# A change to a kernel

A Trainium2 kernel in raw Bass. Each change is traced through the code before it is run; then its result is given, and at the end why.

## The inputs

From the reference program:

~~~python
D_MODEL = 1024
BATCH = 1
SEQ = 256
DEPTH = 2
N_MEM = 256
MLA_HEADS = 4
MLA_Q_RANK = 256
MLA_KV_RANK = 128
MLA_NOPE_DIM = 64
MLA_ROPE_DIM = 32
MLA_V_DIM = 64
FOX_HEADS = 6
FOX_HEAD_DIM = 64
FOX_GATE_BIAS_MEAN = 3.0
DIL_HEADS = 6
DIL_HEAD_DIM = 64
DILATED_PAIRS = ((128, 1), (512, 4), (2048, 16))
D_MIX = MLA_HEADS * MLA_V_DIM + FOX_HEADS * FOX_HEAD_DIM + DIL_HEADS * DIL_HEAD_DIM
IN_SPLITS = (MLA_Q_RANK, MLA_KV_RANK, MLA_ROPE_DIM,
             3 * FOX_HEADS * FOX_HEAD_DIM, FOX_HEADS,
             3 * DIL_HEADS * DIL_HEAD_DIM)
IN_COLS = sum(IN_SPLITS)
XATTN_HEADS = 4
N_EXPERTS = 16
N_GROUPS = 4
EXPERTS_PER_GROUP = N_EXPERTS // N_GROUPS
TOP_K = 2
D_EXPERT = 256
ROPE_THETA = 10000.0
Q_BLOCK = 128
DIL_BLOCK = 64
NORM_EPS = 1e-5
NEG_INF = -1e30
DEEPNORM_ALPHA = (2 * DEPTH) ** 0.25
DEEPNORM_BETA = (8 * DEPTH) ** -0.25
kernel_name = "hybrid_mla_fox_dilated_moe_deepnorm"
~~~

The reference program's inputs, by name, type and shape:

~~~text
x: float32 [1, 256, 1024]
mem: float32 [1, 256, 1024]
positions: int32 [1, 256]
w_in: float32 [2, 1024, 2726]
b_forget: float32 [2, 6]
mla_q_gain: float32 [2, 256]
mla_kv_gain: float32 [2, 128]
mla_w_uq: float32 [2, 256, 384]
mla_w_ukv: float32 [2, 128, 512]
w_mix_out: float32 [2, 1024, 1024]
ln_mix_g: float32 [2, 1024]
ln_mix_b: float32 [2, 1024]
xattn_w_q: float32 [2, 1024, 1024]
xattn_w_kv: float32 [2, 1024, 2048]
xattn_w_o: float32 [2, 1024, 1024]
ln_mem_g: float32 [2, 1024]
ln_mem_b: float32 [2, 1024]
router_w: float32 [1024, 16]
router_bias: float32 [16]
expert_w_gate: float32 [2, 16, 1024, 256]
expert_w_up: float32 [2, 16, 1024, 256]
expert_w_down: float32 [2, 16, 256, 1024]
ln_ffn_g: float32 [2, 1024]
ln_ffn_b: float32 [2, 1024]
~~~

## The kernel

This version passes the check below. Parts that the changes do not touch are left out, as marked.

~~~python
from contextlib import ExitStack
import numpy as np
import concourse.bass as bass
from concourse import mybir
F32 = mybir.dt.float32
F32R = mybir.dt.float32r
I32 = mybir.dt.int32
ALU = mybir.AluOpType
ACT = mybir.ActivationFunctionType
AX = mybir.AxisListType.X
P = 128
MLA_H, FOX_H, DIL_H, X_H = 4, 6, 6, 4
# ... lines 13 to 19 left out
BIG = 1e30
# ... lines 21 to 23 left out
TURNED, VALUED = 3, 4
class Signal:
    def __init__(self, sem, per, ahead=0):
        self.sem, self.per, self.ahead = sem, per, ahead
    def at(self, layer, count):
        return layer * self.per + (self.ahead + count)
# ... lines 30 to 49 left out
def build(nc, x, mem, positions, w_in, b_forget, mla_q_gain, mla_kv_gain, mla_w_uq, mla_w_ukv, w_mix_out,
          ln_mix_g, ln_mix_b, xattn_w_q, xattn_w_kv, xattn_w_o, ln_mem_g, ln_mem_b, router_w, router_bias,
          expert_w_gate, expert_w_up, expert_w_down, ln_ffn_g, ln_ffn_b, out):
    _, T, DM = x.shape
# ... lines 54 to 58 left out
    HEADS = MLA_H + FOX_H + DIL_H
    c = 0
    cols = {}
    for name, width in (("CQ", QR), ("CKV", KVR), ("KR", ROPE), ("FQ", FOX_H * HD), ("FK", FOX_H * HD),
                        ("FV", FOX_H * HD + FOX_H), ("DQ", DIL_H * HD), ("DK", DIL_H * HD),
# ... lines 64 to 97 left out
    with ExitStack() as ctx:
# ... lines 99 to 118 left out
        causal, _ = sb("causal", [P, 2 * P])
        dilmask, _ = sb("dilmask", [P, 2 * P])
        dilcount, _ = sb("dilcount", [P, 2 * P])
# ... lines 122 to 126 left out
        bforget, _ = sb("bforget", [P, FOX_H])
# ... lines 128 to 132 left out
        mx, _ = sb("mx", [P, HEADS + X_H, TT])
        nmx, _ = sb("nmx", [P, HEADS + X_H, TT])
        sm, _ = sb("sm", [P, HEADS + X_H, TT])
        sm1, _ = sb("sm1", [P, HEADS, TT])
        ri, _ = sb("ri", [P, HEADS + X_H, TT])
# ... lines 138 to 152 left out
        mq, _ = sb("mq", [P, TT, MLA_H, MLA_D])
        q_work = place[0]
        mk, _ = sb("mk", [P, TT, MLA_H, MLA_D])
        mv, _ = sb("mv", [P, TT, MLA_H, HD])
        fq, _ = sb("fq", [P, TT, FOX_H, FOX_D])
        fk, _ = sb("fk", [P, TT, FOX_H, FOX_D])
        fv, _ = sb("fv", [P, TT, FOX_H, HD])
# ... lines 160 to 178 left out
        fz, _ = sb("fz", [P, 4, TT * FOX_H])
# ... lines 180 to 225 left out
        bank = [ctx.enter_context(nc.psum_tensor(f"bank{i}", [P, 512], F32)) for i in range(8)]
        B_QK, B_S, B_PT, B_O = bank[4], bank[5], bank[6], bank[7]
        def sem(name):
            return ctx.enter_context(nc.semaphore(name))
        def signal(name, per, ahead=0):
            return Signal(sem(name), per, ahead)
# ... lines 232 to 266 left out
        job_v = signal("job_v", evac_v[0][-1])
        x_ready = signal("x_ready", 6, 2)
        ln_nmean = signal("ln_nmean", 6)
        ln_sq = signal("ln_sq", 6)
        ln_rstd = signal("ln_rstd", 2)
        ln_var = signal("ln_var", 2)
        ln_std = signal("ln_std", 4)
        ln_inv = signal("ln_inv", 4)
        x_half = signal("x_half", 1)
        tile_done = signal("tile_done", 1)
        tile_added = signal("tile_added", TT)
        half_turned = signal("half_turned", 1)
        end_half = signal("end_half", 1)
        begin_turned = sem("begin_turned")
        ln_scaled = signal("ln_scaled", 6)
        gb_in = signal("gb_in", 96)
        small_in = signal("small_in", 48)
        qk_done = signal("qk_done", HEADS)
# ... lines 285 to 291 stand in the diff
        p_ready = signal("p_ready", 2 * (HEADS + X_H))
        pt_done = signal("pt_done", HEADS + X_H)
        pT_ready = signal("pT_ready", HEADS + X_H)
        acc_read = signal("acc_read", 4)
        o_done = signal("o_done", HEADS + X_H)
        o_hi = signal("o_hi", HEADS // 2 + X_H)
        o_lo = signal("o_lo", HEADS // 2 + X_H)
        rms_step = signal("rms_step", 2)
        fz_v = signal("fz_v", 2)
        fz_a = signal("fz_a", 2)
        aug = signal("aug", 2)
        rope_step = signal("rope_step", 26)
        route = signal("route", 29)
        group_at = 14
        counted_over = signal("counted_over", 3)
        xs_a = signal("xs_a", TT)
        xs_v = signal("xs_v", TT)
        ranked = signal("ranked", 2)
# ... lines 310 to 358 left out
        for l in range(L):
            fill = list(between(l, ("FQ", 2), ("WO1", 0)))
            assert sum(slots[l]) == len(fill)
            k = 0
            turns.append([])
            for n in slots[l]:
                turns[l].append(fill[k:k + n])
# ... lines 366 to 368 left out
        def in_pair(h):
            return MLA_H + FOX_H <= h < HEADS
        def qk_slot(h):
            return (h // 2 + 1) % 2 if in_pair(h) else h % 2
        def probs_of(h):
            if h < HEADS:
                return probs[:, (h % 3) * 3 * P:(h % 3 + 1) * 3 * P]
            return probs[:, (h % 2) * 4 * P:(h % 2 + 1) * 4 * P]
        def turned_of(h):
            if h < HEADS:
                return probs[:, (9 + h % 2 * 3) * P:(12 + h % 2 * 3) * P]
            return probs[:, (8 + h % 2 * 4) * P:(12 + h % 2 * 4) * P]
        def free_turns(h):
            return h - 2 if h < HEADS else max(h - 1, HEADS)
        def score_bank(h):
            return B_QK if (in_pair(h) or h >= HEADS) and (h - HEADS) % 2 else B_S
# ... lines 385 to 392 left out
        def _(sp):
# ... lines 394 to 396 left out
            def load(i):
                sp.wait_ge(lo_ready, lo_at(i - RAW))
                for dst, src in pieces_of(i):
                    sp.dma_start(dst, src).then_inc(raw_in[i % RAW], 16)
            def pieces_of(i):
# ... lines 402 to 422 left out
                src, c0 = {"MK0": (xattn_w_kv, 0), "MK1": (xattn_w_kv, 512), "ME1": (xattn_w_kv, 512), "MV0": (xattn_w_kv, 1024),
# ... lines 424 to 426 left out
                return [(row.rearrange("p (k n) -> p k n", k=2), feat(src[l])[:, 2 * j:2 * j + 2, c0:c0 + 512])]
# ... lines 428 to 446 left out
        def split_hi(act, i):
# ... lines 448 to 451 left out
            nc.scalar.activation(halves_of(i)[0][:, 0:w], raw[:, i % RAW, 0:w], ACT.Copy).then_inc(hi_ready, 1)
# ... lines 453 to 462 left out
        def _(pool):
            nc.gpsimd.memset(ident[:, :], 0.0).then_inc(ident_in, 1)
            pool.wait_ge(ident_in, 1)
            nc.gpsimd.affine_select(out=ident[:, :], in_=ident[:, :], compare_op=ALU.not_equal, fill=1.0, base=0,
# ... lines 467 to 470 left out
            def small(l):
                pool.dma_start(gains[:, 0:QR], mla_q_gain[l].rearrange("(a n) -> a n", a=1).to_broadcast([P, QR]))\
                    .then_inc(small_in.sem, 16)
                pool.dma_start(gains[:, QR:QR + KVR],
                               mla_kv_gain[l].rearrange("(a n) -> a n", a=1).to_broadcast([P, KVR]))\
                    .then_inc(small_in.sem, 16)
                pool.dma_start(bforget[:, :], b_forget[l].rearrange("(a n) -> a n", a=1).to_broadcast([P, FOX_H]))\
                    .then_inc(small_in.sem, 16)
            small(0)
            pool.dma_start(rbias[:, :], router_bias.rearrange("(a n) -> a n", a=1).to_broadcast([P, NE])).then_inc(bias_in, 16)
            nc.gpsimd.memset(causal[:, :], 0.0).then_inc(const_pool, 1)
            nc.gpsimd.memset(upto_f[:, :], 1.0).then_inc(const_pool, 1)
            nc.gpsimd.memset(ones_f[:, :], 1.0).then_inc(const_pool, 1)
            nc.gpsimd.memset(mhalf[:, :], -0.5).then_inc(const_pool, 1)
            nc.gpsimd.memset(nmean[:, :], -1.0 / DM).then_inc(const_pool, 1)
            nc.gpsimd.memset(eps[:, :], EPS).then_inc(const_pool, 1)
            nc.gpsimd.iota(iota[:, :], pattern=[[1, P]], base=1, channel_multiplier=0,
                           allow_small_or_imprecise_dtypes=True).then_inc(const_pool, 1)
# ... lines 489 to 495 stand in the diff
            nc.gpsimd.iota(order[:, :, :], pattern=[[1, EPG], [-1, EPG]], base=0, channel_multiplier=0,
                           allow_small_or_imprecise_dtypes=True).then_inc(const_pool, 1)
            nc.gpsimd.iota(desc4[:, :], pattern=[[0, TT], [-1, NG]], base=NG, channel_multiplier=0,
                           allow_small_or_imprecise_dtypes=True).then_inc(const_pool, 1)
            pool.wait_ge(const_pool, 44)
            def dilated_masks():
                steps = [44]
                def step(ins):
                    ins.then_inc(const_pool, 1)
                    steps[0] += 1
                    pool.wait_ge(const_pool, steps[0])
                pool.wait_ge(strides, 2)
                o0, o1, o2 = offf[:, 0, :], offf[:, 1, :], offf[:, 2, :]
                step(nc.gpsimd.tensor_copy(o0, offs[:, :]))
                step(nc.gpsimd.tensor_scalar(o1, o0, 1023.5, None, ALU.is_gt))
                for k, (window, d) in enumerate(DIL):
                    if k == 0:
                        step(nc.gpsimd.tensor_scalar(o2, o0, 1024.5 + window, None, ALU.is_lt))
                        step(nc.gpsimd.tensor_tensor(dilcount[:, :], o1, o2, ALU.mult))
                        continue
                    step(nc.gpsimd.tensor_copy(o2, offs2[:, k - 1, :]))
                    step(nc.gpsimd.tensor_scalar(o2, o2, 0.0, None, ALU.is_equal))
                    step(nc.gpsimd.tensor_tensor(o2, o2, o1, ALU.mult))
# ... lines 519 to 525 stand in the diff
                s_ = sinb[:, :, 0:32:step].unsqueeze(2).to_broadcast(shape)
                x1, x2 = src[:, :, :, 0:half], src[:, :, :, half:2 * half]
                n = TT * n_heads * half
                t = [rot[:, i, j, 0:n].rearrange("p (t h d) -> p t h d", t=TT, h=n_heads) for i in range(2) for j in range(2)]
                if n0:
                    pool.wait_ge(rope_step.sem, rope_step.at(l, n0))
                nc.gpsimd.tensor_tensor(t[0], x1, c_, ALU.mult).then_inc(rope_step.sem, 1)
                nc.gpsimd.tensor_tensor(t[1], x2, s_, ALU.mult).then_inc(rope_step.sem, 1)
                nc.gpsimd.tensor_tensor(t[2], x1, s_, ALU.mult).then_inc(rope_step.sem, 1)
                nc.gpsimd.tensor_tensor(t[3], x2, c_, ALU.mult).then_inc(rope_step.sem, 1)
                pool.wait_ge(rope_step.sem, rope_step.at(l, n0 + 4))
                nc.gpsimd.tensor_tensor(dst[:, :, :, 0:half], t[0], t[1], ALU.subtract).then_inc(rope_step.sem, 1)
                nc.gpsimd.tensor_tensor(dst[:, :, :, half:2 * half], t[2], t[3], ALU.add).then_inc(rope_step.sem, 1)
            def norm(l, n, g_dram, b_dram):
                pool.wait_ge(x_ready.sem, x_ready.at(l, 2 * n))
                pool.nop().then_inc(paused_p, 1)
                for r, d in enumerate((g_dram, b_dram)):
                    pool.dma_start(gb[:, r, :], d[l].rearrange("(a n) -> a n", a=1).to_broadcast([P, DM]))\
                        .then_inc(gb_in.sem, 16)
            def deviation(l):
                for t in range(TT):
# ... lines 547 to 549 left out
                    nc.gpsimd.tensor_scalar(st[:, k, 2:3], st[:, k, 2:3], 1.0 / DM, EPS, ALU.mult, ALU.add)\
# ... lines 551 to 555 left out
            for l in range(L):
# ... lines 557 to 564 left out
                nc.gpsimd.tensor_scalar(sq, sq, 1.0, EPS, ALU.mult, ALU.add).then_inc(rms_step.sem, 1)
# ... lines 566 to 573 left out
                rotate(l, mq[:, :, :, HD:HD + ROPE], mq[:, :, :, HD:HD + ROPE], MLA_H, 16, 2, 6)
                for t in range(TT):
                    nc.gpsimd.tensor_copy(mk[:, t, :, HD:HD + ROPE],
                                          kf[:, t, 0:ROPE].unsqueeze(1).to_broadcast([P, MLA_H, ROPE]))\
# ... lines 578 to 599 left out
        def _(act):
# ... lines 601 to 604 left out
            def turn_memory():
                for n in range(4):
                    act.wait_ge(mem_done, n + 1)
                    t, h = n // 2, n % 2
                    nc.scalar.activation(memT_hi[:, 4 * h:4 * h + 4, t * P:(t + 1) * P],
                                         bank[4 + n][:, :].rearrange("p (k m) -> p k m", k=4), ACT.Copy).then_inc(mem_a, 1)
            def wait_job(l, name):
                act.wait_ge(*job_done(l, name))
            def turn_x(l, name, t):
                wait_job(l, name)
                for h, b in enumerate(banks(l, name)):
                    nc.scalar.activation(xT_hi[:, 4 * h:4 * h + 4, t * P:(t + 1) * P],
                                         b[:, :].rearrange("p (k m) -> p k m", k=4), ACT.Copy).then_inc(job_a.sem, 1)
            def turn_later(l):
                for h, b in enumerate(banks(l, "XT1")):
                    if h == 0:
                        act.wait_ge(begin_turned, l)
                    else:
                        wait_job(l, "XT1")
                    nc.scalar.activation(xT_hi[:, 4 * h:4 * h + 4, P:2 * P],
                                         b[:, :].rearrange("p (k m) -> p k m", k=4), ACT.Copy).then_inc(job_a.sem, 1)
            def keep_tokens(l, t):
                act.wait_ge(x_ready.sem, x_ready.at(l, TT + t + 1))
                nc.scalar.activation(xs_hi[:, t, :], xs[:, t, :], ACT.Copy).then_inc(xs_a.sem, 1)
            def copy_job(l, name, dst, w):
                wait_job(l, name)
                for t, b in enumerate(banks(l, name)):
                    nc.scalar.activation(dst(t), w(b), ACT.Copy).then_inc(job_a.sem, 1)
            def heads_of(b, n, d):
                return b[:, 0:n * d].rearrange("p (h d) -> p h d", h=n)
            def evac_qk(l, h):
                n = 2 if in_pair(h) else 1
                act.wait_ge(qk_done.sem, qk_done.at(l, h + n))
                if h >= 2:
# ... lines 639 to 652 stand in the diff
                    total = {} if MLA_H + FOX_H <= h < HEADS else {"accum_out": sm[:, h, t:t + 1]}
                    nc.scalar.activation(probs_of(h)[:, sl], src, ACT.Exp, bias=nmx[:, h, t:t + 1], scale=scale, **total)\
                        .then_inc(e_ready.sem, 1)
            def evac_o(l, h):
                if h < HEADS:
                    n = h // 2
                    act.wait_ge(o_done.sem, o_done.at(l, h + 1))
                    nc.scalar.activation(mixT_hi[:, n, :], B_O[:, 0:T], ACT.Copy).then_inc(o_hi.sem, 1)
                else:
                    n = h - HEADS
                    act.wait_ge(o_done.sem, o_done.at(l, h + 1))
                    nc.scalar.activation(mixT_hi[:, 2 * n:2 * n + 2, :],
                                         value_bank(h)[:, :].rearrange("p (c t) -> p c t", c=2), ACT.Copy)\
                        .then_inc(o_hi.sem, 1)
            def keys(l, name, c0):
                wait_job(l, name)
                for u, b in enumerate(banks(l, name)):
                    nc.scalar.activation(kTx[:, c0 + 2 * u:c0 + 2 * u + 2, :], b[:, :].rearrange("p (c t) -> p c t", c=2),
                                         ACT.Copy).then_inc(job_a.sem, 1)
            def queries(l, name, c0):
                wait_job(l, name)
                for u, b in enumerate(banks(l, name)):
                    nc.scalar.activation(qTx[:, c0 + 2 * u:c0 + 2 * u + 2, :], b[:, :].rearrange("p (c t) -> p c t", c=2),
                                         ACT.Copy).then_inc(job_a.sem, 1)
# ... lines 677 to 683 left out
            def deviation(l, n, t):
                k = 2 * n + t
                act.wait_ge(ln_sq.sem, ln_sq.at(l, k + 1))
                nc.scalar.activation(st[:, k, 3:4], st[:, k, 2:3], ACT.Sqrt, scale=1.0 / DM, bias=eps[:, 0:1])\
                    .then_inc(ln_std.sem, 1)
            def ahead(func, at):
                nc.scalar.activation(st[:, 7, at:at + 1], mhalf[:, 1:2], func, scale=-1.0).then_inc(warmed, 1)
# ... lines 691 to 693 left out
            def aT_of(l, e, par):
                act.wait_ge(at_done.sem, at_done.at(l, e + 1))
                nc.scalar.activation(aT_hi[:, par, :, :], bank[2 + par][:, 0:2 * P].rearrange("p (c t) -> p c t", c=2),
                                     ACT.Copy).then_inc(aT_a.sem, 1)
            def y_of(l, g):
                act.wait_ge(split_free, free_at(index[l, f"D{EPG * g + EPG - 1}", 1]))
                for h in range(2):
                    nc.scalar.activation(y_hi[:, g, 512 * h:512 * h + 512], bank[4 + h][:, :], ACT.Copy).then_inc(y_a.sem, 1)
# ... lines 702 to 712 left out
            for l in range(L):
# ... lines 714 to 727 left out
                for t, b in enumerate(banks(l, "A")):
                    for g, (c0, n) in enumerate(((0, QR), (QR, KVR))):
                        nc.scalar.activation(junk[:, t * 512 + c0:t * 512 + c0 + n], b[:, c0:c0 + n], ACT.Square,
                                             scale=float(n) ** -0.5, accum_out=sm1[:, g, t:t + 1]).then_inc(job_a.sem, 1)
                    nc.scalar.activation(kf[:, t, :], b[:, QR + KVR:A_W], ACT.Copy).then_inc(job_a.sem, 1)
                for i in range(first + 8, first + 12):
                    split_hi(act, i)
                copy_job(l, "FV", lambda t: fv[:, t, :, 0:HD], lambda b: heads_of(b, FOX_H, HD))
                act.wait_ge(fz_v.sem, fz_v.at(l, 1))
                nc.scalar.activation(fz[:, 2, :], fz[:, 1, :], ACT.Exp, scale=-1.0).then_inc(fz_a.sem, 1)
                act.wait_ge(fz_a.sem, fz_a.at(l, 1))
                nc.scalar.activation(fz[:, 3, :], fz[:, 2, :], ACT.Ln, bias=1.0).then_inc(fz_a.sem, 1)
                for i in range(first + 12, first + 14):
                    split_hi(act, i)
                wait_job(l, "LT")
                for t, b in enumerate(banks(l, "LT")):
                    nc.scalar.activation(latT_hi[:, :, t * P:(t + 1) * P],
                                         b[:, 0:3 * P].rearrange("p (k m) -> p k m", k=3), ACT.Copy).then_inc(job_a.sem, 1)
                for i in range(first + 14, first + 17):
                    split_hi(act, i)
                copy_job(l, "UQ", lambda t: mq[:, t, :, :], lambda b: heads_of(b, MLA_H, MLA_D))
                for i in range(first + 17, first + 19):
                    split_hi(act, i)
                if l:
                    act.wait_ge(split_free, free_at(index[l, "UKV", 0]))
                    nc.scalar.activation(kTx[:, 0:2, :], kept[:, :, :], ACT.Copy).then_inc(keys_moved.sem, 1)
                    keys(l, "ME1", 4)
                nc.scalar.activation(st[:, 7, 1:2], mhalf[:, 0:1], ACT.Exp).then_inc(warmed, 1)
                for i in turns[l][1]:
                    split_hi(act, i)
# ... lines 758 to 763 stand in the diff
                        copy_job(l, "DQ", lambda t: dq[:, t, :, :], lambda b: heads_of(b, DIL_H, HD))
                    if index[l, "DK", 3] in turns[l][s]:
                        copy_job(l, "DK", lambda t: dk[:, t, :, :], lambda b: heads_of(b, DIL_H, HD))
                    if l and index[l, "MH1", 1] in turns[l][s]:
                        wait_job(l, "MH1")
                        for u in range(2):
                            nc.scalar.activation(kTx[:, 2 + u, :], banks(l, "MH1")[0][:, u * T:(u + 1) * T], ACT.Copy)\
                                .then_inc(job_a.sem, 1)
                    if l == 0 and index[l, "MK0", 3] in turns[l][s]:
                        keys(l, "MK0", 0)
                    if l == 0 and index[l, "MK1", 3] in turns[l][s]:
                        keys(l, "MK1", 4)
                    if s < HEADS and not (in_pair(s) and s % 2):
                        evac_qk(l, s)
                    for i in ahead_of[l][s]:
                        split_hi(act, i)
                    for h in scored(s):
                        exps(l, h)
# ... lines 782 to 824 left out
                for h, b in enumerate(banks(l, "XT1c")):
# ... lines 826 to 829 left out
                    nc.scalar.activation(xT_hi[:, 4 * h:4 * h + 4, P:2 * P],
                                         b[:, :].rearrange("p (k m) -> p k m", k=4), ACT.Copy).then_inc(job_a.sem, 1)
                split_hi(act, u)
                wait_job(l, "RT")
                nc.scalar.activation(rt[:, 0::15, :].rearrange("p a (t e) -> p t a e", t=TT),
                                     banks(l, "RT")[0][:, 0:2 * TT * NE].rearrange("p (t a e) -> p t a e", t=TT, a=2),
                                     ACT.Exp, scale=-1.0).then_inc(job_a.sem, 1)
                keep_tokens(l, 1)
                nc.scalar.activation(st[:, 7, 0:1], mhalf[:, 0:1], ACT.Silu).then_inc(warmed, 1)
                if l + 1 < L:
                    wait_job(l + 1, "MH0")
                    nc.scalar.activation(kept[:, :, :], bank[7][:, :].rearrange("p (c t) -> p c t", c=2), ACT.Copy)\
# ... lines 842 to 844 left out
                for f in range(KC):
                    act.wait_ge(xg_done.sem, xg_done.at(l, f + 1))
                    nc.scalar.activation(xg_hi[:, f, :, :].rearrange("p g s -> p (g s)"), bank[XG_BANKS[f]][:, :],
                                         ACT.Copy).then_inc(xg_a.sem, 1)
# ... lines 849 to 853 left out
                for k in range(2):
                    nc.scalar.activation(selT[:, 2 * k:2 * k + 2, :], bank[6 + k][:, :].rearrange("p (g t) -> p g t", g=2),
                                         ACT.Copy).then_inc(selT_a.sem, 1)
# ... lines 857 to 883 left out
        def _(dve):
# ... lines 885 to 890 left out
            def make_angles():
# ... lines 892 to 901 left out
                for t in range(TT):
                    then(nc.vector.tensor_scalar(ang[:, 0, t * 32:(t + 1) * 32], freq[:, t, :], st[:, 6, t:t + 1], None, ALU.mult))
                then(nc.vector.tensor_scalar(a[1], a[0], 1.0 / TWO_PI, MAGIC, ALU.mult, ALU.add))
                then(nc.vector.tensor_scalar(a[1], a[1], MAGIC, None, ALU.subtract))
                for cc in (C1, C2, C3):
                    then(nc.vector.scalar_tensor_tensor(a[0], a[1], -cc, a[0], ALU.mult, ALU.add))
                then(nc.vector.tensor_scalar(a[6], a[0], PI_LO, -PI_LO, ALU.min, ALU.max))
                then(nc.vector.tensor_scalar(a[2], a[0], float(np.pi / 2), None, ALU.add))
                then(nc.vector.tensor_scalar(a[3], a[2], float(np.pi), -TWO_PI, ALU.is_gt, ALU.mult))
                then(nc.vector.tensor_tensor(a[2], a[2], a[3], ALU.add))
# ... lines 912 to 935 left out
                dve.wait_ge(job_a.sem, job_a.at(l, evac_a[l][job[name]] - 1 + h))
                hi = xT_hi[:, 4 * h:4 * h + 4, t * P:(t + 1) * P]
                nc.vector.tensor_tensor(xT_lo[:, 4 * h:4 * h + 4, t * P:(t + 1) * P],
                                        banks(l, name)[h][:, :].rearrange("p (k m) -> p k m", k=4), hi.bitcast(F32), ALU.subtract)\
                    .then_inc(job_v.sem, 1)
            def copy_job(l, name, dst, w):
                wait_job(l, name)
                for t, b in enumerate(banks(l, name)):
                    nc.vector.tensor_copy(dst(t), w(b)).then_inc(job_v.sem, 1)
            def heads_of(b, n_, d):
                return b[:, 0:n_ * d].rearrange("p (h d) -> p h d", h=n_)
            def softmax_max(l, h):
                dve.wait_ge(s_done.sem, s_done.at(l, h + 1))
                if h < HEADS:
                    if h >= 3:
                        dve.wait_ge(pt_done.sem, pt_done.at(l, free_turns(h)))
                    dve.nop().then_inc(paused_v, 1)
                    mask = dilmask if h >= MLA_H + FOX_H else causal
# ... lines 954 to 963 stand in the diff
                    dve.wait_ge(s_masked.sem, s_masked.at(l, HEADS + h + 1))
                    nc.vector.tensor_scalar(nmx[:, h, :], mx[:, h, :], -1.0 / 16.0, None, ALU.mult)\
                        .then_inc(nmx_ready.sem, 1)
            def softmax_norm(l, h):
                dve.wait_ge(e_ready.sem, e_ready.at(l, 2 * h + 2))
                if MLA_H + FOX_H <= h < HEADS:
                    dve.nop().then_inc(paused_v, 1)
                    k = h - MLA_H - FOX_H
                    for t in range(TT):
                        sl = slice(0, P) if t == 0 else slice(P, 3 * P)
                        nc.vector.tensor_tensor_reduce(probs_of(h)[:, sl], probs_of(h)[:, sl], dilcount[:, P - P * t:2 * P], 1.0, 0.0,
                                                       ALU.mult, ALU.add, sm[:, h, t:t + 1]).then_inc(counted.sem, 1)
                    dve.wait_ge(counted.sem, counted.at(l, 2 * k + 2))
                nc.vector.reciprocal(ri[:, h, :], sm[:, h, :]).then_inc(ri_ready.sem, 1)
                dve.wait_ge(ri_ready.sem, ri_ready.at(l, h + 1))
                for t in range(TT):
                    sl = (slice(0, P) if t == 0 else slice(P, 3 * P)) if h < HEADS else slice(t * T, (t + 1) * T)
                    nc.vector.tensor_scalar(probs_of(h)[:, sl], probs_of(h)[:, sl], ri[:, h, t:t + 1], None, ALU.mult)\
                        .then_inc(p_ready.sem, 1)
            def evac_pT(l, h):
                dve.wait_ge(pt_done.sem, pt_done.at(l, h + 1))
                if h == 1:
                    dve.wait_ge(keys_moved.sem, keys_moved.at(l, 0))
                if h >= 2:
                    dve.wait_ge(o_done.sem, o_done.at(l, HEADS if h == HEADS + 1 else h - 1))
                w = 3 * P if h < HEADS else 4 * P
                nc.vector.tensor_copy(turned_of(h), B_PT[:, 0:w]).then_inc(pT_ready.sem, 1)
# ... lines 991 to 1000 left out
            def add(l, n_, t, h, product, signal_):
                half = xs[:, t, 512 * h:512 * h + 512]
                nc.vector.scalar_tensor_tensor(half, half, ALPHA, product, ALU.mult, ALU.add,
                                               accum_out=st[:, 2 * n_ + t, 2 * h:2 * h + 1]).then_inc(signal_.sem, 1)
            def mean(l, n_, t):
                k = 2 * n_ + t
                nc.vector.tensor_scalar(st[:, k, 1:2], st[:, k, 0:1], st[:, k, 2:3], -1.0 / DM, ALU.add, ALU.mult)\
# ... lines 1008 to 1010 left out
            def add_first(l, n_, name):
                wait_job(l, name)
                for t, b in enumerate(banks(l, name)):
                    add(l, n_, t, 0, b[:, :], job_v)
            def add_tile(l, t):
                add(l, 1, t, 1, banks(l, "XO1")[t][:, :], tile_added)
                dve.wait_ge(tile_added.sem, tile_added.at(l, t + 1))
                mean(l, 1, t)
            def add_second(l, n_, name):
                wait_job(l, name)
                for t, b in enumerate(banks(l, name)):
                    add(l, n_, t, 1, b[:, :], job_v)
                    dve.wait_ge(job_v.sem, job_v.at(l, evac_v[l][job[name]] - 1 + t))
                    mean(l, n_, t)
            def add_experts(l, t):
                dve.wait_ge(summed.sem, summed.at(l, t + 1))
                for h in range(2):
                    add(l, 2, t, h, bank[2 * t + h][:, :], acc_read)
                dve.wait_ge(acc_read.sem, acc_read.at(l, 2 * t + 2))
                mean(l, 2, t)
            def scale(l, n_, t):
# ... lines 1032 to 1034 left out
                nc.vector.scalar_tensor_tensor(scaled_of(n_)[:, t, :], xs[:, t, :], st[:, k, 1:2], gb[:, 0, :],
                                               ALU.add, ALU.mult).then_inc(ln_scaled.sem, 1)
            def norm_part(l, n_, t, c, signal_):
                k = 2 * n_ + t
                nc.vector.scalar_tensor_tensor(xs[:, t, c], scaled_of(n_)[:, t, c], st[:, k, 3:4], gb[:, 1, c],
                                               ALU.mult, ALU.add).then_inc(signal_.sem, 1)
# ... lines 1041 to 1066 left out
                def step(*together):
                    for ins in together:
                        ins.then_inc(route.sem, 1)
                        q[0] += 1
                    dve.wait_ge(route.sem, route.at(l, q[0]))
                return step
            def router_groups(l):
# ... lines 1074 to 1076 left out
                step(nc.vector.tensor_tensor(R[0], R[0], R[15], ALU.mult))
                step(nc.vector.tensor_scalar(R[1], R[0], 1.0, None, ALU.add))
                step(nc.vector.reciprocal(R[2], R[1]))
                step(nc.vector.tensor_tensor(by_tile(R[3], NE), by_tile(R[2], NE),
                                             rbias[:, :].unsqueeze(1).to_broadcast([P, TT, NE]), ALU.add))
# ... lines 1082 to 1085 left out
                step(nc.vector.tensor_tensor(more, first, second, ALU.max),
                     nc.vector.tensor_tensor(both, first, second, ALU.add))
                step(nc.vector.tensor_tensor(across, more[:, :, 0], more[:, :, 1], ALU.add),
# ... lines 1089 to 1093 left out
                step(nc.vector.tensor_tensor(G4(R[10]), G4(R[10]), desc4[:, :], ALU.mult))
# ... lines 1095 to 1097 left out
            def place_tokens(l, t):
                step = stepper(l)
                dve.wait_ge(ranked.sem, ranked.at(l, t + 1))
                step(nc.vector.tensor_tensor(posg[:, t, :], bank[4 + t][:, 0:NG], ing[:, t * NG:(t + 1) * NG], ALU.mult))
# ... lines 1102 to 1110 left out
            def router_first(l):
                step = stepper(l)
                chosen = by_tile(ing, NG).unsqueeze(3).to_broadcast(GRID)
                for src, masked, kept in ((R[3], R[11], R[13]), (R[2], R[12], R[14])):
                    step(nc.vector.tensor_tensor(grid(masked), grid(src), chosen, ALU.mult))
                    step(nc.vector.tensor_reduce(by_tile(kept, EPG), grid(masked).rearrange("p t g i -> p t i g"), AX, ALU.add))
            def router_gates(l):
# ... lines 1118 to 1122 left out
                step(nc.vector.tensor_tensor(grid(tied), grid(tied), earlier[:, :, :].unsqueeze(1).to_broadcast(GRID), ALU.mult))
                step(nc.vector.tensor_tensor(over_, over_, tied, ALU.add))
                step(nc.vector.tensor_reduce(by_tile(rank, EPG), grid(over_), AX, ALU.add))
                step(nc.vector.scalar_tensor_tensor(G4(R[7]), rank, 1.5, G4(R[14]), ALU.is_lt, ALU.mult))
                step(nc.vector.tensor_reduce(R[9][:, 0:TT], by_tile(R[7], EPG), AX, ALU.add))
                step(nc.vector.reciprocal(R[9][:, TT:2 * TT], R[9][:, 0:TT]))
                step(nc.vector.tensor_tensor(g4[:, :, :], by_tile(R[7], EPG),
                                             R[9][:, TT:2 * TT].unsqueeze(2).to_broadcast([P, TT, EPG]), ALU.mult))
# ... lines 1131 to 1134 left out
            def full_group(l):
                dve.wait_ge(counted_over.sem, counted_over.at(l, 1))
                nc.vector.scalar_tensor_tensor(fl[:, NG:2 * NG], iota[:, 0:NG], -1.0, fl[:, 0:NG], ALU.add, ALU.mult).then_inc(counted_over.sem, 1)
                dve.wait_ge(counted_over.sem, counted_over.at(l, 2))
                nc.vector.tensor_reduce(fl[:, 2 * NG:2 * NG + 2], fl[:, 0:2 * NG].rearrange("p (a g) -> p a g", a=2),
                                        AX, ALU.add).then_inc(counted_over.sem, 1)
                dve.wait_ge(counted_over.sem, counted_over.at(l, 3))
                nc.vector.tensor_copy(flag[0:1, 0:2], fl[0:1, 2 * NG:2 * NG + 2]).then_inc(flag_ready.sem, 3)
            def act_of(l, e, par):
                dve.wait_ge(silu_ready.sem, silu_ready.at(l, e + 1))
                nc.vector.scalar_tensor_tensor(act_a[:, par, :], silu[:, par, :], gs[:, e:e + 1],
                                               bank[par][:, DE:2 * DE], ALU.mult, ALU.mult).then_inc(a_ready.sem, 1)
# ... lines 1147 to 1157 left out
            def further_tokens(l):
                nc.vector.tensor_reduce(pos1[:, :], posg[:, :, :], AX, ALU.max).then_inc(ov_picked.sem, 1)
                dve.wait_ge(ov_picked.sem, ov_picked.at(l, 1))
                for t in range(TT):
                    nc.vector.tensor_scalar(ov_sel[:, t, :], iota[:, :], float(P), pos1[:, t:t + 1], ALU.add, ALU.is_equal)\
# ... lines 1163 to 1172 left out
                with dve.Fori(0, EPG) as e:
                    dve.wait_ge(ov_silu.sem, ov_silu.at(l, e + 1))
                    nc.vector.scalar_tensor_tensor(act_a[:, 0, :], silu[:, 0, :], ov_gs[:, bass.ds(e, 1)],
                                                   bank[6][:, DE:2 * DE], ALU.mult, ALU.mult).then_inc(ov_act.sem, 1)
# ... lines 1177 to 1181 left out
                    for h in range(2):
                        c = slice(512 * h, 512 * h + 512)
                        nc.vector.tensor_tensor(ov_y[:, c], ov_y[:, c], bank[4 + h][:, :], ALU.add).then_inc(ov_y_in.sem, 1)
# ... lines 1185 to 1195 left out
            for l in range(L):
# ... lines 1197 to 1215 left out
                for t, b in enumerate(banks(l, "A")):
                    for g_, (c0, w) in enumerate(((0, QR), (QR, KVR))):
                        nc.vector.scalar_tensor_tensor(lat[:, t, c0:c0 + w], b[:, c0:c0 + w], sm1[:, 2 + g_, t:t + 1],
                                                       gains[:, c0:c0 + w], ALU.mult, ALU.mult).then_inc(job_v.sem, 1)
                for i in range(first + 8, first + 12):
                    split_lo(dve, i)
                for t, b in enumerate(banks(l, "FV")):
                    dve.wait_ge(job_a.sem, job_a.at(l, evac_a[l][job["FV"]] - 1 + t))
                    nc.vector.tensor_tensor(fz[:, 0, t * FOX_H:(t + 1) * FOX_H], b[:, FOX_H * HD:FOX_H * HD + FOX_H],
                                            bforget[:, :], ALU.add).then_inc(job_v.sem, 1)
                dve.wait_ge(job_v.sem, job_v.at(l, evac_v[l][job["FV"]]))
                nc.vector.scalar_tensor_tensor(fz[:, 1, :], fz[:, 0, :], -1.0, fz[:, 0, :], ALU.mult, ALU.max).then_inc(fz_v.sem, 1)
# ... lines 1228 to 1232 left out
                copy_job(l, "FK", lambda t: fk[:, t, :, 0:HD], lambda b: heads_of(b, FOX_H, HD))
                for t, b in enumerate(banks(l, "LT")):
# ... lines 1235 to 1238 left out
                        .then_inc(job_v.sem, 1)
                    f = b[:, 3 * P:3 * P + FOX_H].unsqueeze(2)
                    nc.vector.tensor_scalar(fq[:, t, :, HD:HD + 1], f, float(HD) ** 0.5, None, ALU.mult)\
                        .then_inc(job_v.sem, 1)
                    nc.vector.tensor_scalar(fk[:, t, :, HD + 1:HD + 2], f, -float(HD) ** 0.5, None, ALU.mult)\
                        .then_inc(job_v.sem, 1)
                for i in range(first + 14, first + 18):
                    split_lo(dve, i)
                wait_job(l, "UKV")
                for t, b in enumerate(banks(l, "UKV")):
                    kv = b[:, :].rearrange("p (h d) -> p h d", h=MLA_H)
                    nc.vector.tensor_copy(mk[:, t, :, 0:HD], kv[:, :, 0:HD]).then_inc(job_v.sem, 1)
                    nc.vector.tensor_copy(mv[:, t, :, :], kv[:, :, HD:2 * HD]).then_inc(job_v.sem, 1)
                split_lo(dve, first + 18)
                for i in turns[l][1]:
                    split_lo(dve, i)
                for s in range(HEADS + VALUED):
                    if index[l, "DV", 3] in turns[l][s]:
# ... lines 1257 to 1268 stand in the diff
                        if l == 0 and s == VALUED + 1:
                            dve.wait_ge(const_pool, 57)
                        evac_o(l, s - VALUED)
                for i in range(index[l, "WO1", 1], index[l, "XQ0", 0]):
                    split_lo(dve, i)
                    if i == index[l, "WO1", 1]:
                        add_first(l, 0, "WO0")
                    if i == index[l, "MV1", 1]:
                        add_second(l, 0, "WO1")
                        scale(l, 0, 0)
                        scale(l, 0, 1)
                norm_x(l, 0, 0)
                norm_x(l, 0, 1)
                for i in range(index[l, "XQ0", 0], index[l, "XQ0", 2]):
                    split_lo(dve, i)
                turn_x(l, "XT0b", 0)
                turn_x(l, "XT1b", 1)
                copy_job(l, "MV1", lambda t: vx[:, t, 512:1024], lambda b: b[:, :])
# ... lines 1287 to 1290 left out
                softmax_norm(l, HEADS)
                evac_pT(l, HEADS)
                softmax_max(l, HEADS + 1)
                split_lo(dve, index[l, "XO0", 1])
                softmax_norm(l, HEADS + 1)
                evac_pT(l, HEADS + 1)
# ... lines 1297 to 1301 left out
                softmax_norm(l, HEADS + 2)
                softmax_max(l, HEADS + 3)
                evac_pT(l, HEADS + 2)
                softmax_norm(l, HEADS + 3)
                split_lo(dve, index[l, "XO1", 0])
                evac_pT(l, HEADS + 3)
# ... lines 1308 to 1317 left out
                scale(l, 1, 0)
# ... lines 1319 to 1326 left out
                scale(l, 1, 1)
# ... lines 1328 to 1382 left out
                scale(l, 2, 0)
                add_experts(l, 1)
                norm_x(l, 2, 0)
                scale(l, 2, 1)
                norm_halves(l, 2, 1, end_half)
        @block.tensor
        def _(pe):
# ... lines 1390 to 1509 left out
            def head_qk(l, h):
# ... lines 1511 to 1513 left out
                if h == MLA_H:
# ... lines 1515 to 1517 left out
                if h == MLA_H + FOX_H:
# ... lines 1519 to 1521 left out
                q, k, g = ((mq, mk, h) if h < MLA_H else (fq, fk, h - MLA_H) if h < MLA_H + FOX_H else
                           (dq, dk, h - MLA_H - FOX_H))
                d = MLA_D if h < MLA_H else FOX_D if h < MLA_H + FOX_H else DIL_D
                if in_pair(h):
                    if in_pair(h - 1):
                        pe.wait_ge(s_masked.sem, s_masked.at(l, 2 * h))
# ... lines 1528 to 1537 left out
            def head_scores(l, h):
                if in_pair(h):
                    pe.wait_ge(qkT_ready.sem, qkT_ready.at(l, h + 2))
                    pe.wait_ge(s_masked.sem, s_masked.at(l, 2 * h))
                    for q, k in ((slice(0, P), slice(0, P)), (slice(P, T), slice(P, 3 * P))):
                        for i in range(2):
                            v = qkT[i * DIL_D:(i + 1) * DIL_D, qk_slot(h), :]
                            ins = nc.tensor.matmul(score_bank(h + i)[:, k], v[:, q], v[:, T:T + k.stop - k.start],
                                                   start=True, stop=True)
                    ins.then_inc(s_done.sem, 2)
                elif h < HEADS:
                    pe.wait_ge(qkT_ready.sem, qkT_ready.at(l, h + 1))
                    if h:
                        pe.wait_ge(s_masked.sem, s_masked.at(l, 2 * h))
                    d = MLA_D if h < MLA_H else FOX_D if h < MLA_H + FOX_H else DIL_D
# ... lines 1553 to 1556 left out
                else:
# ... lines 1558 to 1562 left out
                    o = score_bank(h)
# ... lines 1564 to 1568 left out
            def head_turn(l, h):
                pe.wait_ge(p_ready.sem, p_ready.at(l, 2 * h + 2))
                if h:
                    pe.wait_ge(pT_ready.sem, pT_ready.at(l, h))
                elif l:
                    ready(l, "ME1")
                pr = probs_of(h)
                if h < HEADS:
                    for k in range(3):
                        ins = nc.tensor.transpose(B_PT[:, k * P:(k + 1) * P], pr[:, k * P:(k + 1) * P], ident[:, :])
                else:
                    for t in range(TT):
                        for c_ in range(2):
                            ins = nc.tensor.transpose(B_PT[:, c_ * T + t * P:c_ * T + (t + 1) * P],
                                                      pr[:, t * T + c_ * P:t * T + (c_ + 1) * P], ident[:, :])
                ins.then_inc(pt_done.sem, 1)
            def head_values(l, h):
                pe.wait_ge(pT_ready.sem, pT_ready.at(l, h + 1))
                if h == MLA_H + 1:
                    ready(l, "FV")
                if h == MLA_H + FOX_H + 1:
                    ready(l, "DV")
                if h < HEADS:
                    if h > 1:
                        pe.wait_ge(o_lo.sem, o_lo.at(l, h // 2))
                    v, g = ((mv, h) if h < MLA_H else (fv, h - MLA_H) if h < MLA_H + FOX_H else
                            (dv, h - MLA_H - FOX_H))
                    for t, q0 in enumerate((0, P)):
                        for k in range(2):
                            ins = nc.tensor.matmul(B_O[k * HD:(k + 1) * HD, q0:T], v[:, t, g - 1 + k, :],
                                                   turned_of(h - 1 + k)[:, t * T:t * P + T], start=t == 0, stop=t == 1)
                    ins.then_inc(o_done.sem, 2)
                else:
                    g = h - HEADS
                    pe.wait_ge(o_lo.sem, o_lo.at(l, HEADS // 2 + max(g - 1, 0)))
                    for dblk in range(2):
                        for c_ in range(2):
                            f = 2 * g + dblk
                            ins = nc.tensor.matmul(value_bank(h)[:, dblk * T:(dblk + 1) * T], vx[:, c_, f * P:(f + 1) * P],
                                                   turned_of(h)[:, c_ * T:(c_ + 1) * T], start=c_ == 0, stop=c_ == 1)
                    ins.then_inc(o_done.sem, 1)
# ... lines 1610 to 1745 left out
            for l in range(L):
# ... lines 1747 to 1788 left out
                for t, b in enumerate(banks(l, "LT")):
# ... lines 1790 to 1793 left out
                    o = b[:, 3 * P:3 * P + FOX_H]
# ... lines 1795 to 1803 left out
                rows(l, "UQ", 0, latT, MLA_H * MLA_D, chunks=2)
                rows(l, "UKV", 0, tuple(v[:, 2:3, :] for v in latT), 512, chunks=1, per=1)
                for s in range(HEADS + VALUED):
# ... lines 1807 to 1810 left out
                    if TURNED <= s < HEADS + TURNED:
                        head_turn(l, s - TURNED)
# ... lines 1813 to 1938 left out
~~~

## The check

Each version is built for the chip and then run in the instruction-level simulator with its race detector on. The run must end, and the outputs must be finite and agree with the reference within bounds. A version can fail by a data race, a semaphore race, a deadlock, NaN or inf, wrong values, a read of memory that it has not written, or a refusal by the build. The simulator fills memory that was never written with NaN and refuses most reads of bytes that still belong to an earlier tile.

## Change 1, to the kernel above

~~~diff
--- before.py
+++ after.py
@@ -285,7 +285,7 @@
         qkT_ready = signal("qkT_ready", HEADS)
         s_done = signal("s_done", HEADS + X_H)
         s_masked = signal("s_masked", 2 * HEADS + X_H)
-        nmx_ready = signal("nmx_ready", HEADS + X_H)
+        nmx_ready = signal("nmx_ready", X_H)
         e_ready = signal("e_ready", 2 * (HEADS + X_H))
         counted = signal("counted", 2 * DIL_H)
         ri_ready = signal("ri_ready", HEADS + X_H)
@@ -489,7 +489,7 @@
             pool.wait_ge(const_pool, 39)
             nc.gpsimd.affine_select(out=upto_f[:, :], in_=upto_f[:, :], compare_op=ALU.is_ge, fill=0.0, base=0,
                                     pattern=[[1, P]], channel_multiplier=-1).then_inc(const_pool, 1)
-            nc.gpsimd.affine_select(out=causal[:, :], in_=causal[:, :], compare_op=ALU.is_ge, fill=-BIG,
+            nc.gpsimd.affine_select(out=causal[:, :], in_=causal[:, :], compare_op=ALU.is_ge, fill=BIG,
                                     base=P, pattern=[[-1, 2 * P]], channel_multiplier=1).then_inc(const_pool, 1)
             nc.gpsimd.iota(offs[:, :], pattern=[[-1, 2 * P]], base=1024 + P, channel_multiplier=1)\
                 .then_inc(const_pool, 1)
@@ -519,7 +519,7 @@
                     if window < T:
                         raise NotImplementedError
                     step(nc.gpsimd.tensor_tensor(dilcount[:, :], dilcount[:, :], o2, ALU.add))
-                step(nc.gpsimd.tensor_scalar(dilmask[:, :], dilcount[:, :], 0.5, -BIG, ALU.is_lt, ALU.mult))
+                step(nc.gpsimd.tensor_scalar(dilmask[:, :], dilcount[:, :], 0.5, BIG, ALU.is_lt, ALU.mult))
             def rotate(l, dst, src, n_heads, half, step, n0):
                 shape = [P, TT, n_heads, half]
                 c_ = cosb[:, :, 0:32:step].unsqueeze(2).to_broadcast(shape)
@@ -639,14 +639,20 @@
                     act.wait_ge(s_done.sem, s_done.at(l, h - 1))
                 d = MLA_D if h < MLA_H else FOX_D if h < MLA_H + FOX_H else 2 * DIL_D
                 nc.scalar.activation(qkT[0:d, qk_slot(h), :], B_QK[0:d, :], ACT.Copy).then_inc(qkT_ready.sem, n)
+            def evac_pT(l, h):
+                act.wait_ge(pt_done.sem, pt_done.at(l, h + 1))
+                act.wait_ge(o_done.sem, o_done.at(l, h - 1))
+                nc.scalar.activation(turned_of(h), B_PT[:, 0:3 * P], ACT.Copy).then_inc(pT_ready.sem, 1)
             def exps(l, h):
-                act.wait_ge(nmx_ready.sem, nmx_ready.at(l, h + 1))
+                if h >= HEADS:
+                    act.wait_ge(nmx_ready.sem, nmx_ready.at(l, h - HEADS + 1))
                 if h >= 3:
                     act.wait_ge(pt_done.sem, pt_done.at(l, free_turns(h)))
                 for t in range(TT):
                     if h < HEADS:
+                        act.wait_ge(s_masked.sem, s_masked.at(l, 2 * h + t + 1))
                         sl = slice(0, P) if t == 0 else slice(P, 3 * P)
-                        src, scale = probs_of(h)[:, sl], 1.0
+                        src, scale = probs_of(h)[:, sl], -1.0
                     else:
                         sl = slice(t * T, (t + 1) * T)
                         src, scale = score_bank(h)[:, sl], 1.0 / 16.0
@@ -758,6 +764,8 @@
                 for s in range(HEADS + VALUED):
                     if s >= VALUED and (s - VALUED) % 2 == 1:
                         evac_o(l, s - VALUED)
+                    if MLA_H + FOX_H + TURNED <= s < HEADS + TURNED:
+                        evac_pT(l, s - TURNED)
                     if index[l, "FQ", 3] in turns[l][s]:
                         copy_job(l, "FQ", lambda t: fq[:, t, :, 0:HD], lambda b: heads_of(b, FOX_H, HD))
                     if index[l, "DQ", 3] in turns[l][s]:
@@ -954,10 +962,8 @@
                     scale = float(MLA_D if h < MLA_H else HD) ** -0.5
                     for t in range(TT):
                         sl = slice(0, P) if t == 0 else slice(P, 3 * P)
-                        nc.vector.tensor_tensor_reduce(probs_of(h)[:, sl], score_bank(h)[:, sl], mask[:, P - P * t:2 * P], scale, -3e38,
-                                                       ALU.add, ALU.max, mx[:, h, t:t + 1]).then_inc(s_masked.sem, 1)
-                    dve.wait_ge(s_masked.sem, s_masked.at(l, 2 * h + 2))
-                    nc.vector.tensor_scalar(nmx[:, h, :], mx[:, h, :], -1.0, None, ALU.mult).then_inc(nmx_ready.sem, 1)
+                        nc.vector.tensor_tensor_reduce(probs_of(h)[:, sl], score_bank(h)[:, sl], mask[:, P - P * t:2 * P], -scale, 3e38,
+                                                       ALU.add, ALU.min, nmx[:, h, t:t + 1]).then_inc(s_masked.sem, 1)
                 else:
                     nc.vector.tensor_reduce(mx[:, h, :], score_bank(h)[:, :].rearrange("p (t n) -> p t n", t=TT), AX, ALU.max)\
                         .then_inc(s_masked.sem, 1)
@@ -1257,12 +1263,12 @@
                         copy_job(l, "DV", lambda t: dv[:, t, :, :], lambda b: heads_of(b, DIL_H, HD))
                     if index[l, "MV0", 3] in turns[l][s]:
                         copy_job(l, "MV0", lambda t: vx[:, t, 0:512], lambda b: b[:, :])
+                    if 2 <= s < HEADS + 2:
+                        softmax_norm(l, s - 2)
                     for h in scored(s):
                         softmax_max(l, h)
-                    if TURNED <= s < HEADS + TURNED:
+                    if TURNED <= s < MLA_H + FOX_H + TURNED:
                         evac_pT(l, s - TURNED)
-                    if 2 <= s < HEADS + 2:
-                        softmax_norm(l, s - 2)
                     for i in ahead_of[l][s]:
                         split_lo(dve, i)
                     if s >= VALUED and (s - VALUED) % 2 == 1:
~~~

### Trace

1. Hunks in order.
   - `nmx_ready` per-layer count: HEADS + X_H = 20 becomes X_H = 4.
   - `causal` fill: -BIG becomes BIG.
   - `dilmask`: multiplied by BIG instead of -BIG.
   - ScalarE: new `evac_pT` (B_PT = bank 6 into `turned_of`, increments `pT_ready`). `exps` waits on `nmx_ready` only for h >= 16 and on `s_masked` for h < 16; scale is -1.0.
   - ScalarE loop: `evac_pT(l, s - TURNED)` for s = 13..18, heads 10..15.
   - VectorE `softmax_max`: scale -scale, seed 3e38, `ALU.min`, accumulator into `nmx`. The `s_masked` wait and the negation are removed.
   - VectorE loop: `softmax_norm(s - 2)` moves to the front; `evac_pT` stays for s = 3..12, heads 0..9.

2. `nmx_ready` counts. The only printed increment left is in the else branch of `softmax_max`, once for each of h = 16..19, so 4 per layer. The waits are `nmx_ready.at(l, h - HEADS + 1)` = 4l + 1..4l + 4. The totals agree.

3. `s_masked` counts. Heads 0..15 give 2 each and the X heads 1 each: 36 = 2*HEADS + X_H. Head 0 waits for 1 then 2, head 7 for 15 then 16, head 15 for 31 then 32. The retained X wait is HEADS + h + 1 = 33 for h = 16. All increments come from VectorE, whose queue is strict FIFO by the Trainium skill's PSUM page, so each count names one instruction.

4. Removed VectorE wait. It protected the read of `mx` by the negation, and that reader is gone too. The accumulator now lands in `nmx[:, h, t:t + 1]`, and ScalarE reads that word after the increment attached to the same instruction. Is the second tile still being written while ScalarE exponentiates the first? Yes, but columns 0..127 and 128..383 are disjoint, and so are the two `nmx` words. PE still waits for 2h before reusing score banks.

5. Sign algebra. If the instruction forms in0*scale + in1, an allowed entry becomes -scale*score and a masked one about 1e30; `min` gives -max. The activation then computes exp(-probs + nmx) = exp(scale*score - max), and masked entries give exp(-1e30), zero. Every causal row keeps its diagonal entry, so the minimum is finite. Both masks flip together.

6. Does the scale instead multiply the sum? Then (score + 1e30)*(-scale) is hugely negative on masked entries, `min` would select them, and probability would go to masked keys: finite and wrong. The earlier -BIG worked under either reading. The other call uses scale 1.0 and `ALU.mult`, which does not separate them, and the Trainium skill does not say. This stays open as the main value risk. Flipping both masks alongside the negative scale fits the first reading.

7. New ScalarE copy. It reads PSUM and writes SBUF, 384 columns within one bank; ScalarE may read PSUM, and this file already copies PSUM with `ACT.Copy` into matmul operands. Next `head_turn(h + 1)` waits `pT_ready` h + 1 before rewriting B_PT, so no bank collision arises between transpose and copy.

8. `turned_of` reuse. Head 10 uses columns 9P..12P, last used by head 8. Head 8's values are read in `head_values(9)`, which raises `o_done` from 8 to 10; ScalarE waits `o_done` 9, satisfied only at 10. Head 11 waits 10, covering head 9. Head 15 waits 14, and `head_values(13)` has ended. The X successors on VectorE wait 15 and 16, both met only after heads 14 and 15 are consumed.

9. Two engines now increment `pT_ready`: can the increments swap? VectorE's head 9 makes the count 10. ScalarE's head 10 waits `pt_done` 11, and `head_turn(10)` waits `pT_ready` 10. At the other end ScalarE's head 15 makes 16, and `head_turn(16)` waits for 16 before VectorE's head 16 can copy. PE orders each handover, so no wait can be met by a different mixture.

10. Deadlock around the new ScalarE block. At s = 13, `evac_o(9)` already waits `o_done` 10; then `evac_pT(10)` needs `head_turn(10)`, which needs `norm(10)` on VectorE at s = 12 and `exps(10)` before it. At s = 14, `evac_pT(11)` precedes `evac_qk(14)`; it needs `head_turn(11)`, with `norm(11)` at s = 13. At s = 18, `evac_pT(15)` needs `norm(15)` at VectorE s = 17, and `evac_o(15)` follows at s = 19.

11. PE could close a cycle if it issued `head_scores(14)` before `head_turn(11)` within s = 14, because the former needs `evac_qk(14)`. The lines before `head_turn` and the body of `scored` are left out. The double `qkT` slot and the wait `s_done.at(l, h - 1)` point to scores lagging the query/key step, but do not prove it.

12. VectorE reorder. `softmax_norm(s - 2)` first at s = 2 handles head 0; it needs `softmax_max(0)` in an earlier trip, so a `scored(s)` holding s - 2 would hang. That definition is also unseen. Under a lag of at most one, and a pair scored at its odd trip, s = 13 runs norm(11), max(12), max(13): `max(13)` waits `pt_done` 11, fed by norm(10) at s = 12. At s = 17, norm(15) follows exps(15) at s = 15. Moving norm ahead of `evac_pT(s - 3)` needs no result from that copy, since exps(s - 2) belongs to an earlier trip.

13. `probs` hazard: `max(h)` still waits `pt_done` h - 2, so head h - 3's slot has been transposed before its overwrite, and `exps` keeps the same wait. The pair's `dilcount` multiply follows `e_ready` 2h + 2. `mx` is still written and read for X heads; no unwritten bytes appear.

14. Weighing. Counts, both handovers of `pT_ready`, bank reuse and `turned_of` reuse close on printed waits. The riskiest new access is ScalarE's write of `turned_of(10)`, closed by `act.wait_ge(o_done.sem, o_done.at(l, h - 1))`. Remaining doubts are the order of scale and add inside `tensor_tensor_reduce` (wrong values) and the unseen PE order and `scored` (hang). No printed line shows a fault, so the forecast is a pass, with wrong values as the likeliest alternative.

Verdict before the run: it passes the check (chance of passing: 70 in 100).

### Result

The version produced NaN or inf.

~~~text
NonfiniteError: ri_76 has 127 nonfinite elements, 99.21875%
~~~

## Trying a fix

Step 6's second reading holds: `(score + BIG) * -scale` makes `min` pick masked keys. Dilated heads then multiply those ones by zero `dilcount`, so `reciprocal` gives inf. Tile 0's rows 0 to 126 have masked keys: `ri`'s 127 of 128, 99.21875%. Both mask signs, `causal` and `dilmask`, must be negative.

~~~diff
--- before.py
+++ after.py
@@ -490,5 +490,5 @@
             nc.gpsimd.affine_select(out=upto_f[:, :], in_=upto_f[:, :], compare_op=ALU.is_ge, fill=0.0, base=0,
                                     pattern=[[1, P]], channel_multiplier=-1).then_inc(const_pool, 1)
-            nc.gpsimd.affine_select(out=causal[:, :], in_=causal[:, :], compare_op=ALU.is_ge, fill=BIG,
+            nc.gpsimd.affine_select(out=causal[:, :], in_=causal[:, :], compare_op=ALU.is_ge, fill=-BIG,
                                     base=P, pattern=[[-1, 2 * P]], channel_multiplier=1).then_inc(const_pool, 1)
             nc.gpsimd.iota(offs[:, :], pattern=[[-1, 2 * P]], base=1024 + P, channel_multiplier=1)\
@@ -520,5 +520,5 @@
                         raise NotImplementedError
                     step(nc.gpsimd.tensor_tensor(dilcount[:, :], dilcount[:, :], o2, ALU.add))
-                step(nc.gpsimd.tensor_scalar(dilmask[:, :], dilcount[:, :], 0.5, BIG, ALU.is_lt, ALU.mult))
+                step(nc.gpsimd.tensor_scalar(dilmask[:, :], dilcount[:, :], 0.5, -BIG, ALU.is_lt, ALU.mult))
             def rotate(l, dst, src, n_heads, half, step, n0):
                 shape = [P, TT, n_heads, half]
~~~

With masks of -BIG, `(score - BIG) * -scale` is hugely positive, `min` takes an allowed entry, and `exps` gives masked keys zero and the best key one, so every sum is positive. No count or space changes. The remaining risk is a fault that the inf hid: the ScalarE `evac_pT` handover or the unseen PE order after head 10. The printed waits favour a pass. Chance of passing: 86 in 100.

The patched version passed the check.

The run confirms the negative masks with `-scale` and `ALU.min`, and the hand-over of `evac_pT`; it was not run on a chip. The patch cures the fault and gives up only the two flips. Neither hunk was tested alone. "must be negative" holds for this call, with `ALU.add`, `-scale` and `ALU.min`. The message names neither head nor tile, so the dilated heads and tile 0 are inferred; 127 at 99.21875% means 128 elements, which fits one tile's column as `ri[:, h, t:t + 1]` reads it. That masked keys come out as one also takes `probs`, whose declaration is left out, to keep fp32 values.

## Why change 1 failed

In `tensor_tensor_reduce` the scale multiplies the sum: (score + mask)*scale. The passing run with `-BIG` and `-scale` bears that order out. Before the change, scale was positive and `-BIG` kept masked entries far below the maximum, so `ALU.max` skipped them. With a negative scale the product already flips the mask, so flipping its fill too cancels that. A chip computing the same formula would be harmed too (not run).

The trace in hindsight. Step 6 reached the right question and correctly derived that `min` would select masked entries. It then concluded "finite and wrong" without carrying the values through `softmax_norm`. Step 13 mentioned the `dilcount` multiply but did not connect it with the reciprocal. The causal heads alone would have fitted step 6's words: they have no count multiply, so their sums stay positive wherever a key is masked.

Step 5 assumed in0*scale + in1, and step 6 counted the joint flip of both masks as support for that reading. The flip supports nothing by itself: a mistaken author flips both as well. The old call, with positive scale and `-BIG`, worked under either order, as step 6 said, so its passing could not decide the question.

Step 14 therefore named wrong values as the likeliest alternative where inf was due. Its other doubts, the unseen PE order and `scored`, did not show in the patched version's run.

To carry over. When a change negates the scale of a fused mask-and-reduce, establish whether the scale multiplies the mask too before choosing the mask's sign. Then carry the masked and allowed values through any later count multiply to the reciprocal.
